# A change to a kernel

A Trainium2 kernel in raw Bass. Each change is traced through the code before it is run; then its result is given, and at the end why.

## The inputs

From the reference program:

~~~python
D_MODEL = 2048
BATCH = 1
SEQ = 256
DEPTH = 1
DEC_BATCH = 8
DEC_SEQ = 4
PAST_LEN = 2048
PAGE_SIZE = 128
RET_HEADS = 4
RET_DK = 256
RET_DV = 512
RET_CHUNK = 128
ROPE_BASE = 10000.0
RET_QK = RET_HEADS * RET_DK
RET_V = RET_HEADS * RET_DV
RWKV_HEADS = 16
RWKV_N = 64
RWKV_W = RWKV_HEADS * RWKV_N
DECAY_LORA = 64
AAA_LORA = 64
GATE_LORA = 160
SHIFT_W = 3 * RWKV_W + DECAY_LORA + AAA_LORA + GATE_LORA
D_FF = 5632
NORM_EPS = 1e-6
GN_EPS_RET = 1e-6
GN_EPS_RWKV = 64e-5
PROJ_W = 2 * RET_QK + 2 * RET_V + SHIFT_W + 2 * D_MODEL
Z_SPLITS = (RET_QK, 2 * RET_QK, 2 * RET_QK + RET_V, 2 * RET_QK + 2 * RET_V,
            2 * RET_QK + 2 * RET_V + SHIFT_W, 2 * RET_QK + 2 * RET_V + SHIFT_W + D_MODEL)
S_SPLITS = (RWKV_W, 2 * RWKV_W, 3 * RWKV_W, 3 * RWKV_W + DECAY_LORA, 3 * RWKV_W + DECAY_LORA + AAA_LORA)
kernel_name = "retention_rwkv7_gated_macaron_step"
_drawn_inputs = setup_inputs
def setup_inputs(seed: int = 0) -> dict:
    key = jax.random.key(seed)
    ks = jax.random.split(key, 32)
    f32 = jnp.float32
    L = DEPTH
    D = D_MODEL
    def nrm(k, shape, s):
        return jax.random.normal(k, shape, f32) * s
    return {
        "x_prompt": nrm(ks[0], (BATCH, SEQ, D), 1.0),
        "x_sample": nrm(ks[1], (DEC_BATCH, DEC_SEQ, D), 1.0),
        "state_ret": nrm(ks[2], (L, DEC_BATCH, RET_HEADS, RET_DK, RET_DV), 0.3),
        "state_rwkv": nrm(ks[3], (L, DEC_BATCH, RWKV_HEADS, RWKV_N, RWKV_N), 0.3),
        "state_shift": nrm(ks[4], (L, DEC_BATCH, SHIFT_W), 1.0),
        "norm_ffn1": 1.0 + nrm(ks[5], (L, D), 0.05),
        "ffn1_w_gu": nrm(ks[6], (L, D, 2 * D_FF), D ** -0.5),
        "ffn1_w_down": nrm(ks[7], (L, D_FF, D), D_FF ** -0.5),
        "norm_mix": 1.0 + nrm(ks[8], (L, D), 0.05),
        "w_in": nrm(ks[9], (L, D, PROJ_W), D ** -0.5),
        "w_ret_o": nrm(ks[10], (L, RET_V, D), RET_V ** -0.5),
        "rwkv_mu": jax.random.uniform(ks[11], (L, SHIFT_W), f32),
        "rwkv_w0": jax.random.uniform(ks[12], (L, RWKV_W), f32, -4.0, 0.0),
        "rwkv_w_up": nrm(ks[13], (L, DECAY_LORA, RWKV_W), 0.5 * DECAY_LORA ** -0.5),
        "rwkv_a0": nrm(ks[14], (L, RWKV_W), 0.5),
        "rwkv_a_up": nrm(ks[15], (L, AAA_LORA, RWKV_W), AAA_LORA ** -0.5),
        "rwkv_g_up": nrm(ks[16], (L, GATE_LORA, RWKV_W), GATE_LORA ** -0.5),
        "rwkv_k_k": 0.85 + nrm(ks[17], (L, RWKV_W), 0.05),
        "rwkv_k_a": 1.0 + nrm(ks[18], (L, RWKV_W), 0.05),
        "rwkv_r_k": nrm(ks[19], (L, RWKV_HEADS, RWKV_N), 0.1),
        "rwkv_ln_w": 1.0 + nrm(ks[20], (L, RWKV_W), 0.05),
        "rwkv_ln_b": nrm(ks[21], (L, RWKV_W), 0.01),
        "w_rwkv_o": nrm(ks[22], (L, RWKV_W, D), RWKV_W ** -0.5),
        "w_out": nrm(ks[23], (L, D, D), D ** -0.5),
        "norm_ffn2": 1.0 + nrm(ks[24], (L, D), 0.05),
        "ffn2_w_gu": nrm(ks[25], (L, D, 2 * D_FF), D ** -0.5),
        "ffn2_w_down": nrm(ks[26], (L, D_FF, D), D_FF ** -0.5),
        "norm_final": 1.0 + nrm(ks[27], (D,), 0.05),
    }
def setup_inputs(seed=0):
    import zlib
    import numpy as np
    out = dict(_drawn_inputs(seed))
    spreads = {}
    factors = {'rwkv_ln_w': 4.606, 'rwkv_ln_b': 25.687, 'norm_ffn2': 3.068}
    for name, (base, spread) in spreads.items():
        noise = np.random.default_rng([zlib.crc32(name.encode()), seed]).standard_normal(out[name].shape)
        drawn = base * np.exp(spread * noise) if base else spread * noise
        out[name] = __import__('jax').numpy.asarray(drawn.astype(out[name].dtype))
    for name, factor in factors.items():
        out[name] = (out[name] * factor).astype(out[name].dtype)
    return out
~~~

## The kernel

This version passes the check below. Parts that the changes do not touch are left out, as marked.

~~~python
from contextlib import ExitStack
import numpy as np
import concourse.bass as bass
from concourse import mybir
F32, F32R = mybir.dt.float32, mybir.dt.float32r
ALU, ACT = mybir.AluOpType, mybir.ActivationFunctionType
P = 128
D = 2048
KT = D // P
FF = 5632
HALF = FF // 2
HT = HALF // P
SEQ, SB, ST = 256, 8, 4
NS = SB * ST
# ... lines 15 to 17 left out
RW = 1024
PAIRS = RW // P
N = 64
CH = 64
BLK = 2048
EPS = 1e-6
GN_EPS = 64e-5
KAPPA = float(np.exp(np.float32(-0.5)))
GATE1 = 160 - P
PP = 3 * P + 8
C_W0, C_A0, C_KK, C_KA, C_RK, C_LNW, C_LNB, C_OKA = (3 * P + n for n in range(8))
SHP = 3 * SB + 3
RC = 384 + NS + SB * NS + 11 + NS
C_QD = 384 + NS
C_KD = C_QD + SB * NS
C_KA0, C_KB0, C_KS, C_V1, C_V2, C_K1, C_K2 = (C_KD + n for n in (2, 4, 6, 7, 8, 9, 10))
C_FOLD = C_KD + 11
# ... lines 35 to 41 stand in the diff
GATE_BLOCKS = 2 * GATE_PAIRS
PARTS = 16
LINES, APART, LOW_APART = 256, 144, 48
LOW_AT = (3, 10)
FIRST_MIX = (2, 5, 8, 11, 14)
RET_PE = ("turned", "scores", "cross0", "kv_s00", "kv_s01", "o_prompt", "kv0", "kv1", "cross1", "kv_s10", "kv_s11", "o_turned",
          "norm")
RET_ACT = ("v_out", "k_out", "v_s_out", "k_s_out", "o_s0", "o_prompt_out", "state0", "state1", "squared", "root")
RET_DVE = ("gathered", "q_owned", "masked", "v_parts", "k_owned", "o_s_added", "o_sample_back", "summed", "done")
EACH_PE = ("lora", "kk_sum", "bonus", "turned", "prods", "prods_s")
EACH_ACT = ("up_high", "square", "gates", "exps", "root", "rk_high", "turned_s", "turned_out")
EACH_DVE = ("up_low", "square_low", "summed", "kk_max", "rk", "rk_low", "abk", "bonus", "masked", "masked_s")
RW_PE = tuple(f"{n}{q}" for q in range(2) for n in EACH_PE) + ("x1", "nv") + tuple(
    f"{w}{s}" for s in LEVELS for w in ("y", "d")) + (
    "gh", "upd0", "u_s", "u1", "upd1", "u2", "upd2", "u_s_turned", "u3", "upd3", "upd_s", "out", "out_s", "mean", "var")
RW_ACT = tuple(f"{n}0" for n in EACH_ACT) + ("eye",) + tuple(f"{n}1" for n in EACH_ACT) + ("nv_out",) + tuple(f"y_out{s}" for s in LEVELS) + (
    "h_out", "us_out", "y_out", "y_high", "y_square", "y_root")
RW_DVE = tuple(f"{n}{q}" for q in range(2) for n in EACH_DVE) + ("x1", "xt1") + tuple(
    f"{x}{s}" for s in LEVELS[:-1] for x in ("xm", "x")) + (f"x{LEVELS[-1]}",) + (
    "u0", "s1", "u1", "s2", "u2", "s3", "u_s", "u3", "s4", "s_add", "s_s", "y", "y_low", "centred", "y_square_low", "done")
RW_POOL = ("lm1", "lm2", "lm4", "v_own") + tuple(f"lm{s}" for s in LEVELS[2:]) + ("u_own",)
RET_GAPS = (("turned", 2.0), ("scores", 3.2), ("kv_s0", 0.8), ("kv_s1", 2.2), ("kv_s2", 2.2), ("kv1", 6.9),
            ("kv_s3", 0.8), ("kv_s4", 2.1), ("kv_s5", 1.3), ("o_turned", 1.7), ("summed", 1.4), ("norm", 0.6))
EACH_GAPS = (("lora", 2.8), ("kk_sum", 3.6), ("kk_root", 4.2), ("kk_exps", 1.6), ("kk_bonus", 1.5), ("turned", 1.7))
RW_GAPS = (("prods_s0", 2.1), ("prods_s1", 4), ("x1", 2.2), ("y2", 0.9), ("d2", 0.9), ("y4", 0.9), ("d4", 0.9), ("y8", 0.9),
           ("d8", 0.9), ("y16", 0.9), ("d16", 0.9), ("y32", 0.9), ("d32", 0.6), ("gh", 1.2), ("upd0", 0.5), ("u1", 0.6), ("upd1", 0.8),
           ("u2", 0.6), ("upd2", 0.8), ("u3", 0.6), ("upd3", 0.6), ("upd_s", 1.2), ("out", 1.8), ("mean", 2.9), ("var", 1))
def each(q):
    return tuple((f"rw_{n}{q}", w) for n, w in EACH_GAPS) + (("rw_" + RW_GAPS[q][0], RW_GAPS[q][1]),)
GAPS = tuple(("ret_" + n, w) for n, w in RET_GAPS) + each(0) + each(1) + tuple(("rw_" + n, w) for n, w in RW_GAPS[2:])
def parts(blocks):
    total, seen, out = sum(w for _, w in GAPS), 0, {}
    for name, w in GAPS:
        first = round(PARTS * blocks * seen / total)
        seen += w
        out[name] = range(first, round(PARTS * blocks * seen / total))
    return out
def last_block(j):
    return 2 * j + 1 if j < 8 else 8 + j
def build(nc, d):
    with ExitStack() as ctx:
        place = [-(-nc.sbuf_base // 32) * 32]
        def sb(name, shape, dt=F32, at=None):
            size = int(np.prod(shape[1:])) * 4
            offset = place[0] if at is None else at
            if at is None:
                place[0] += -(-size // 32) * 32
            return nc.alloc_sbuf_tensor_at("sb_" + name, list(shape), dt, offset=offset)
        def sem(name):
            return ctx.enter_context(nc.semaphore(name))
        psum = ctx.enter_context(nc.psum_tensor("psum", [P, 8, 512], F32))
        raw = sb("raw", [P, 2, BLK])
        weights_at = place[0]
        w_hi = sb("w_hi", [P, 2, BLK], F32R)
        def align(apart):
            place[0] += (weights_at + apart // 32 * 32 - place[0]) % LINES
        def halves_of(name, tiles, at=None):
            if at is None:
                align(APART)
            ahead = APART % 32 // 4
# ... lines 102 to 109 stand in the diff
        own = sb("own", [P, SB])
        h_hi, h_lo = halves_of("h", KT)
        gains = sb("gains", [P, 4, KT])
        mean_w = sb("mean_w", [P, P])
        head_w = sb("head_w", [P, P], F32R)
        ident = sb("ident", [P, P])
        arena = place[0]
        x = sb("x", [P, KT, T])
        g_hi, g_lo = halves_of("g", HT)
        gate = sb("gate", [P, 2, T])
        prod = sb("prod", [P, 2, T])
        sq = sb("sq", [P, 2, T])
        sum_sq = sb("sum_sq", [P, 2, T])
        scale = sb("scale", [P, T])
        align(APART)
        xg_at = place[0]
        xg_hi, xg_lo = halves_of("xg", KT)
# ... lines 127 to 138 left out
        fold3 = sb("fold3", [P, 3 * NS], at=qk_at + 32 * T + 4 * P)
# ... lines 140 to 145 left out
        levels_m = sb("levels_m", [P, 1 + len(LEVELS), CH])
        tri = sb("tri", [P, 2, CH])
        tri_s = sb("tri_s", [P, 2, CH])
        eye = sb("eye", [P, CH])
        run_m = sb("run_m", [P, T])
# ... lines 151 to 156 left out
        mp = sb("mp", [P, NB, 4, CH])
        lm_at = place[0]
        lm = sb("lm", [P, NB, CH])
        xm_at = place[0]
        xm = sb("xm", [P, NB, CH])
        xt = sb("xt", [P, NB, CH])
# ... lines 163 to 188 left out
        ym = sb("ym", [P, NB, CH])
        nv = sb("nv", [P, NB, CH])
# ... lines 191 to 195 left out
        v_own = sb("v_own", [P, SB, N])
# ... lines 197 to 199 left out
        u_own = sb("u_own", [P, SB, N], at=xm_at)
# ... lines 201 to 220 left out
        assert place[0] <= temps + 2 * 4 * NB * CH
# ... lines 222 to 282 left out
        rw_pe, rw_act, rw_dve, rw_pool = sem("rw_pe"), sem("rw_act"), sem("rw_dve"), sem("rw_pool")
# ... lines 284 to 374 left out
        def _(sp):
# ... lines 376 to 378 left out
            def run(ph, times, src, widths, begun=0):
                def body(i):
                    for j, cols in enumerate(widths):
# ... lines 382 to 443 left out
        def _(pe):
# ... lines 445 to 486 left out
            def mean(r):
                def run():
                    if r == 0:
                        pe.wait_ge(loaded, 16 * LOADS)
# ... lines 491 to 527 left out
            def projections(i):
                for n in range(MIX_BLOCKS):
                    for q in range(PARTS):
                        if n == 2 and q == 0:
                            pe.wait_ge(mix_loaded, 16 * MIX_LOADS)
                            pe.wait_ge(strips_out, 1)
                            pe.matmul(psum[0:3 * GATE1, 5, 0:T], fold3[:, :], rot[:, 0, :], start=True, stop=True).then_inc(strips_joined, 1)
# ... lines 535 to 557 left out
                def step(mm):
                    mm.then_inc(ret_pe, 1)
                def after(s, steps, name):
                    pe.wait_ge(s, at(steps, name, h))
# ... lines 562 to 636 left out
                update(1, 0)
                weave("ret_kv_s4")
                pe.wait_ge(s_new, h * SB + 6)
                pe.sem_inc(parted, 1)
                update(1, 1)
                weave("ret_kv_s5")
                pe.wait_ge(s_new, h * SB + 7)
                for m in range(VT):
                    mm = pe.matmul(psum[:, 4, m * NS:(m + 1) * NS], o_s[:, m * P:(m + 1) * P], rc[:, C_FOLD:RC], start=True, stop=True)
                step(mm)
                weave("ret_o_turned")
                weave("ret_summed")
                after(ret_dve, RET_DVE, "summed")
                step(pe.matmul(psum[:, 7, 0:T], mean_w[:, :], o_sq[:, 0, :], start=True, stop=True))
                weave("ret_norm")
            halves = (slice(0, 64), slice(64, P))
            across = ((halves[0], halves[1]), (halves[1], halves[0]))
# ... lines 654 to 659 stand in the diff
                def after(s, steps, name):
                    pe.wait_ge(s, at(steps, name, i))
                def mixed(q):
                    if q:
                        after(rw_dve, RW_DVE, "masked_s0")
                    after(rw_dve, RW_DVE, f"up_low{q}")
                    triple = ((up_hi, lora_hi), (up_hi, lora_lo), (up_lo, lora_hi))
                    for n, (up, low) in enumerate(triple):
                        for v, bank in ((halves[0], 4), (halves[1], 5)):
                            pe.matmul(psum[:, bank, 0:T], up[v, 0, :], low[v, 0, :], start=(n == 0), stop=(n == 2))
                    for n, (up, low) in enumerate(triple):
                        pe.matmul(psum[:, 6, 0:T], up[:, 1, :], low[:, 1, :], start=(n == 0), stop=False)
                    step(pe.matmul(psum[:, 6, 0:T], up_hi[0:3 * GATE1, 2, :], lora_3[:, :], start=False, stop=True))
                    weave(f"rw_lora{q}")
                    if q == 0:
                        pe.wait_ge(ret_act, at(RET_ACT, "root", i))
                    after(rw_dve, RW_DVE, f"square_low{q}")
# ... lines 677 to 701 left out
                    for tt in range(2):
                        for n, s in enumerate((bc, kc)):
# ... lines 704 to 717 left out
                    for n, s in enumerate((bc, kc)):
# ... lines 719 to 726 left out
                after(rw_pool, RW_POOL, "lm1")
                pe.sem_inc(parted, 1)
                for t in range(NB):
                    for v in halves:
                        even = ident[v, v].rearrange("p (b two) -> p b two", two=2)[:, :, 0]
                        mm = pe.matmul(psum[v, 5, t * 32:(t + 1) * 32], lm[v, t, :], even, start=True, stop=True)
                    if t:
                        for v, w in across:
                            odd = lm[v, t, :].rearrange("p (b two) -> p b two", two=2)[:, :, 1]
                            mm = pe.matmul(psum[w, 7, t * 32:(t + 1) * 32], ident[v, v], odd, start=True, stop=True)
                step(mm)
                for t in range(1, NB):
                    q, hd, tt = (t - 1) // 4, (t - 1) // 2 % 2, (t - 1) % 2
                    for v in halves:
                        pe.matmul(psum[v, 4, (t - 1) * N:t * N], mp[v, t, 2, :], tok[v, q, tt, 3, halves[hd]],
                                  start=True, stop=True)
                for v in halves:
                    mm = pe.matmul(psum[v, 6, 0:N], mp[v, 0, 2, :], tok_s[v, 3, :], start=True, stop=True)
                step(mm)
                weave("rw_x1")
                after(rw_act, RW_ACT, "eye")
                before = "x1", "xt1"
                for s in LEVELS:
                    after(rw_pool, RW_POOL, f"lm{s}")
                    after(rw_dve, RW_DVE, before[0])
                    if s == 2:
                        after(rw_act, RW_ACT, "nv_out")
# ... lines 754 to 763 stand in the diff
                    after(rw_act, RW_ACT, f"y_out{s}")
                    pe.sem_inc(parted, 1)
# ... lines 766 to 773 stand in the diff
                    step(mm)
                    weave(f"rw_d{s}")
                    before = f"xm{s}", f"x{s}"
                after(rw_dve, RW_DVE, f"x{LEVELS[-1]}")
                pe.sem_inc(parted, 1)
                for q in range(2):
                    for hd in range(2):
                        for tt in range(2):
                            t = 1 + 4 * q + 2 * hd + tt
                            c = (2 * q + tt) * CH
                            for v in halves:
                                pe.matmul(psum[v, 4 + hd, c:c + CH], xt[v, t, :], nv[v, t, :], start=(q == 0 and tt == 0),
                                          stop=False, skip_group_check=True)
                for q in range(2):
                    v = halves[q]
                    pe.matmul(psum[v, 4, 256:256 + N], xt[v, 0, :], nv[v, 0, :], start=False, stop=False, skip_group_check=True)
                for q in range(2):
                    for tt in range(2):
                        for hd, h in order:
                            t = 1 + 4 * q + 2 * hd + tt
                            c = (2 * q + tt) * CH
                            pe.matmul(psum[halves[hd], 6 + h, c:c + CH], tok[halves[h], q, tt, 0, halves[hd]],
                                      xt[halves[h], t, :], start=True, stop=True, skip_group_check=True)
                for hd, q in order:
                    mm = pe.matmul(psum[halves[hd], 6 + q, 256:256 + NS], tok_s[halves[q], 0, :],
                                   xt[halves[q], 0, hd * NS:(hd + 1) * NS], start=True, stop=True, skip_group_check=True)
# ... lines 800 to 848 left out
                after(rw_pool, RW_POOL, "u_own")
                pe.sem_inc(parted, 1)
                for n, right in ((1, u_own), (2, v_own)):
# ... lines 852 to 900 left out
            pe.wait_ge(mix_loaded, 16 * MIX_LOADS)
# ... lines 902 to 925 left out
        def _(act):
# ... lines 927 to 939 left out
            def root_begins():
                act.activation(first_root[:, :], eps_c[:, 0:1], ACT.Sqrt)
            def root(r):
                act.wait_ge(mean_made, r + 1)
                act.activation(scale[:, :], psum[:, 4, 0:T], ACT.Sqrt, bias=eps_c[:, 0:1]).then_inc(root_made, 1)
# ... lines 945 to 962 left out
            act.activation(first_root[:, :], eps_c[:, 0:1], ACT.Copy)
# ... lines 964 to 1049 left out
            act.wait_ge(mix_loaded, 16 * MIX_LOADS)
# ... lines 1051 to 1089 left out
            def retention(h, weave):
                def step(ins):
                    ins.then_inc(ret_act, 1)
                def after(s, steps, name):
                    act.wait_ge(s, at(steps, name, h))
# ... lines 1095 to 1148 left out
                step(act.activation(r_scale[:, :], psum[:, 7, 0:T], ACT.Sqrt, bias=eps_c[:, 0:1], scale=float(D // DV)))
# ... lines 1150 to 1156 left out
            def rwkv(i, weave, final=False):
                def step(ins):
                    ins.then_inc(rw_act, 1)
                def after(s, steps, name):
                    act.wait_ge(s, at(steps, name, i))
                def mixed(q):
# ... lines 1163 to 1185 left out
                        units_free_of_retention(act, i)
                    after(rw_pe, RW_PE, f"turned{q}")
                    r = slice(64 * q, 64 * q + 64)
                    step(act.activation(tok_s[r, :, :].rearrange("p a n -> p (a n)"), psum[r, 6, 0:4 * N], ACT.Copy))
                    step(act.activation(tok[:, q, :, :, :].rearrange("p a b c -> p a (b c)"), psum[:, 4:6, :], ACT.Copy))
                    weave(f"rw_turned{q}")
                    if not q:
                        ch.do(act.activation(xm[:, :, :], eye[:, :].unsqueeze(1).broadcast_to([P, NB, CH]), ACT.Copy), wait=False)
                        step(act.activation(xt[:, 1:NB, :], eye[:, :].unsqueeze(1).broadcast_to([P, NB - 1, CH]), ACT.Copy))
                    if not q:
                        act.wait_ge(pp_landed[1], i * 32 + 32)
                        after(rw_dve, RW_DVE, "masked0")
                        step(act.activation(up_hi[:, :, :], pp2[:, 1, 0:3 * P].rearrange("p (a m) -> p a m", m=P), ACT.Copy))
                    weave(f"rw_prods_s{q}")
                for q in range(2):
                    mixed(q)
                after(rw_pe, RW_PE, "nv")
# ... lines 1203 to 1216 stand in the diff
                    weave(f"rw_d{s}")
                ch.do(act.activation(hs[:, :, 1, :], ar[:, :, 1, SEQ:T], ACT.Copy), wait=False)
                after(rw_pe, RW_PE, "gh")
                ch.do(act.activation(hs[:, :, 0, :], psum[:, 6:8, 256:256 + NS], ACT.Copy), wait=False)
                step(act.activation(hT[:, :, :, :].rearrange("p a b c -> p a (b c)"), psum[:, 6:8, 0:256], ACT.Copy))
                weave("rw_gh")
                after(rw_pe, RW_PE, "u_s")
                for q in range(2):
                    ins = act.activation(us[:, q, :, :].rearrange("p a (b t) -> p b a t", t=ST),
                                         psum[:, 7, 320 + 64 * q:384 + 64 * q].rearrange("p (b a t) -> p b a t", a=2, t=ST), ACT.Copy)
                    step(ins) if q else ch.do(ins, wait=False)
                for name in ("upd0", "u1", "upd1", "u2", "upd2", "u3", "upd3", "upd_s"):
                    weave("rw_" + name)
                after(rw_pe, RW_PE, "out")
                for h in range(2):
                    dst = ysb[:, :, 0:SEQ].rearrange("p q (a h t) -> p h q a t", a=2, h=2)[:, h]
                    ins = act.activation(dst, psum[:, 6 + h, 0:256].rearrange("p (q a t) -> p q a t", q=2, a=2), ACT.Copy)
# ... lines 1234 to 1242 left out
                step(act.activation(y_rms[:, :, :], psum[:, 4:6, 0:T], ACT.Sqrt, bias=eps_c[:, 1:2]))
# ... lines 1244 to 1294 left out
        def _(dve):
# ... lines 1296 to 1314 left out
            do(dve.memset(eps_c[:, 0:1], EPS), wait=False)
            do(dve.memset(eps_c[:, 1:2], GN_EPS))
# ... lines 1317 to 1328 left out
            def add_first_squares(pairs):
                for k in pairs:
                    dve.wait_ge(first_squares, k + 1)
                    to = first_sq[:, 0:2, :] if k == 1 else sum_sq[:, :, :]
                    do(dve.tensor_tensor(sum_sq[:, :, :], to, first_sq[:, 2 * k:2 * k + 2, :], ALU.add))
            def feed(n):
                for f in range(2):
# ... lines 1336 to 1387 left out
                    if f == 0:
                        add(4, 8, bd, gd, DOWN, 0.5, following=ffn[n][1][0][0])
                    else:
                        add(4, 8, bd, gd, DOWN, 0.5, 2 * n + 1, None if n else lora_ph[0])
            def twice(v):
                return v[:, :].unsqueeze(1).broadcast_to([P, 2, T])
            def add(times, per, b, g, cols, factor, r=None, following=None):
                def take(i, j):
# ... lines 1396 to 1400 left out
                    do(dve.scalar_tensor_tensor(out=x[:, pr, :], in0=psum[:, s:s + 2, 0:T], scalar=factor, in1=x[:, pr, :],
                                                op0=ALU.mult, op1=ALU.add))
# ... lines 1403 to 1407 left out
                def take_squares(i, j):
# ... lines 1409 to 1416 left out
                    do(dve.tensor_tensor(sum_sq[:, :, :], sum_sq[:, :, :], sq[:, :, :], ALU.add))
# ... lines 1418 to 1457 left out
            def shift(out, tmp, z, mu):
# ... lines 1459 to 1462 left out
                do(dve.scalar_tensor_tensor(out=out[:, 0:SEQ], in0=tmp[:, 0:SEQ], scalar=mu, in1=z[:, 1:1 + SEQ],
                                            op0=ALU.mult, op1=ALU.add), wait=False)
                do(dve.scalar_tensor_tensor(out=oq, in0=tq, scalar=mu, in1=zq[:, :, 1:], op0=ALU.mult, op1=ALU.add))
# ... lines 1466 to 1516 left out
            dve.wait_ge(mix_loaded, 16 * MIX_LOADS)
# ... lines 1518 to 1540 left out
            def rotate(i, ph, j):
# ... lines 1542 to 1554 left out
                do(dve.tensor_tensor(qk[:, 2 * (j - 3) + 1, :], rot[:, 0, :], rot[:, 1, :], ALU.add))
# ... lines 1556 to 1562 left out
            def shift_pair(i, q, a):
                z = zs[:, a, q, :]
                do(dve.tensor_copy(samples(z[:, 1 + SEQ:])[:, :, 0], shp[:, q, a * SB:(a + 1) * SB]))
                shift(rkv2[:, q, a, :], rot[:, a % 2, :], z, shp[:, q, 3 * SB + a:3 * SB + a + 1])
# ... lines 1567 to 1586 left out
            def retention(h, weave):
                def after(s, steps, name):
                    dve.wait_ge(s, at(steps, name, h))
                def step(ins):
                    ins.then_inc(ret_dve, 1)
# ... lines 1592 to 1603 left out
                step(dve.scalar_tensor_tensor(out=sc_3[:, :], in0=scores[:, 384:384 + NS], scalar=rc[:, C_K2:C_K2 + 1],
                                              in1=sc_3[:, :].bitcast(F32), op0=ALU.mult, op1=ALU.add))
                after(ret_act, RET_ACT, "v_s_out")
                step(dve.scalar_tensor_tensor(out=v_3[:, :], in0=psum[:, 5, :], scalar=rc[:, C_V2:C_V2 + 1],
                                              in1=v_3[:, :].bitcast(F32), op0=ALU.mult, op1=ALU.add))
                after(ret_act, RET_ACT, "k_s_out")
                for half in range(2):
                    ins = dve.scalar_tensor_tensor(out=k_own[:, half, :], in0=psum[:, 4, 0:DK],
                                                   scalar=rc[:, C_KB0 + half:C_KB0 + half + 1],
                                                   in1=k_own[:, half, :].bitcast(F32), op0=ALU.mult, op1=ALU.add)
                    step(ins) if half else do(ins, wait=False)
                weave("ret_scores")
                def states(half, e):
                    after(ret_pe, RET_PE, f"kv_s{half}{e}")
                    for pr in range(2):
                        u = 2 * e + pr
                        dve.scalar_tensor_tensor(out=s_ret[:, u, :, :], in0=s_ret[:, u, :, :], scalar=rc[:, C_KS:C_KS + 1],
                                                 in1=psum[:, 4 + 2 * pr:6 + 2 * pr, :], op0=ALU.mult, op1=ALU.add).then_inc(s_new, 1)
# ... lines 1622 to 1628 left out
                step(dve.tensor_tensor(o_s[:, :], o_s[:, :], psum[:, 6, :], ALU.add))
# ... lines 1630 to 1638 left out
                do(dve.tensor_tensor(o_sq[:, 0:2, :], o_sq[:, 0:2, :], o_sq[:, 2:4, :], ALU.add))
                step(dve.tensor_tensor(o_sq[:, 0, :], o_sq[:, 0, :], o_sq[:, 1, :], ALU.add))
# ... lines 1641 to 1652 left out
            def retention_low(n):
                for k in range(3 * n, min(3 * n + 3, RH * VT)):
                    dve.wait_ge(o_hi, k + 1)
                    dve.tensor_tensor(or_lo[:, k, :], o_ret[:, k, :], or_hi[:, k, :].bitcast(F32), ALU.subtract).then_inc(o_lo, 1)
            def rwkv(i, weave, final=False):
                def after(s, steps, name):
                    dve.wait_ge(s, at(steps, name, i))
                def step(ins):
                    ins.then_inc(rw_dve, 1)
                def mul(out, a, b, wait=True):
                    do(dve.tensor_tensor(out, a, b, ALU.mult), wait=wait)
                def mixed(q):
# ... lines 1665 to 1668 left out
                    do(dve.tensor_scalar(c(C_OKA), c(C_KA), -1.0, 1.0, ALU.mult, ALU.add), wait=False)
# ... lines 1670 to 1672 left out
                    do(dve.tensor_tensor_scan(csum[:, 0, :], run_m[:, :], wa[:, 0, :], 0.0, ALU.mult, ALU.add))
# ... lines 1674 to 1680 left out
                    do(dve.tensor_scalar(k2[:, :], wa[:, 1, :], c(C_KA), c(C_OKA), ALU.mult, ALU.add))
# ... lines 1682 to 1708 left out
                    t2 = tri[:, :, :].rearrange("p a i -> p (a i)").unsqueeze(1).broadcast_to([P, 4, 2 * CH])
# ... lines 1710 to 1716 left out
                    step(dve.tensor_tensor(mp[r, 0, :, :].rearrange("p (n a) i -> p n (a i)", a=2),
                                           psum[r, 4, 0:4 * CH].rearrange("p (n i) -> p n i", n=2),
                                           tri_s[r, :, :].rearrange("p a i -> p (a i)").unsqueeze(1).broadcast_to([64, 2, 2 * CH]),
                                           ALU.mult))
                    if not q:
                        up_low(1, i)
                    weave(f"rw_prods_s{q}")
                for q in range(2):
                    mixed(q)
                after(rw_pool, RW_POOL, "lm1")
                do(dve.tensor_tensor(xt[:, 0, :], lm[:, 0, :], eye[:, :], ALU.add), wait=False)
                after(rw_act, RW_ACT, "eye")
                after(rw_pe, RW_PE, "x1")
                ev = xm[:, :, :].rearrange("p q (b two) -> p q b two", two=2)[:, :, :, 0]
                step(dve.tensor_tensor(ev, ev, psum[:, 5, 0:32 * NB].rearrange("p (q b) -> p q b", q=NB), ALU.add))
                od = xt[:, 1:NB, :].rearrange("p q (b two) -> p q b two", two=2)[:, :, :, 1]
                step(dve.tensor_tensor(od, od, psum[:, 7, 32:32 * NB].rearrange("p (q b) -> p q b", q=NB - 1), ALU.add))
# ... lines 1734 to 1744 stand in the diff
                        x2 = xm[:, 1:NB, :].rearrange("p q (b two s) -> p q b two s", two=2, s=s)[:, :, :, 0]
# ... lines 1746 to 1752 stand in the diff
                    retention_low(len(LEVELS))
                else:
                    shift_pair(i + 1, 1, 2)
                after(rw_pe, RW_PE, "gh")
                def take_u(n):
                    tt, h = divmod(n, 2)
                    r = slice(64 * h, 64 * h + 64)
                    step(dve.tensor_copy(um[r, tt, :, :, :],
                                         psum[r, 4:6, 0:256].rearrange("p d (q a i) -> p d q a i", q=2, a=2)[:, :, :, tt]))
                take_u(0)
                weave("rw_gh")
                for n in range(1, 5):
                    after(rw_pe, RW_PE, f"upd{n - 1}")
                    new = psum[:, 6 + (n - 1) % 2, 0:2 * N].rearrange("p (q i) -> p q i", q=2)
                    if n > 1:
                        do(dve.tensor_tensor(stt[:, :, :], new, st[:, n - 2, :, :], ALU.add))
                        new = stt[:, :, :]
# ... lines 1770 to 1783 left out
                step(dve.tensor_tensor(s0, s0, psum[:, 4:6, :], ALU.add))
# ... lines 1785 to 1789 left out
                do(dve.tensor_tensor(ysb[:, :, SEQ:T], psum[:, 6:8, 256:256 + NS], us[:, :, 1, :], ALU.add), wait=False)
                after(rw_pe, RW_PE, "out_s")
                step(dve.tensor_tensor(ysb[:, :, CH:SEQ], ysb[:, :, CH:SEQ],
                                       psum[:, 4, :].rearrange("p (q t) -> p q t", q=2)[:, :, CH:SEQ], ALU.add))
# ... lines 1794 to 1812 left out
                for q in range(2):
                    do(dve.scalar_tensor_tensor(out=yc[:, q, :], in0=yc[:, q, :], scalar=pp2[:, q, C_LNB:C_LNB + 1],
                                                in1=bonus[:, q, :], op0=ALU.add, op1=ALU.add), wait=(q == 1))
# ... lines 1816 to 1832 left out
            for a in range(3):
                for q in range(2):
                    shift_pair(0, q, a)
# ... lines 1836 to 1840 left out
            def product(i, j, n):
# ... lines 1842 to 1854 left out
                if n:
                    dve.tensor_tensor(prod_m[:, :, :], prod_m[:, :, :], part[:, pr, :], ALU.add).then_inc(merged, 1)
# ... lines 1857 to 1876 left out
            product(PAIRS // 2 - 1, 1, 0)
            split(0, rw_o_ph[0] + 1)
            for n in range(PAIRS):
                product(n // 2, n % 2, 1)
                split(0, rw_o_ph[0] + n + 2)
                merged_rest(n // 2, n % 2)
            add(4, 4, *w_out_ph, BLK, 1.0, 2, ffn[1][0][0][0])
            feed(1)
            inverse_root(3)
            dve.wait_ge(gained, 4 * KT)
            for n in range(KT // 2):
                pr = slice(2 * n, 2 * n + 2)
                dve.tensor_tensor(x[:, pr, :], x[:, pr, :], twice(scale), ALU.mult).then_inc(normed, 1)
        @block.gpsimd
        def _(pool):
            for dst, src in ((mean_w, "mean_w"), (ident, "ident")):
                pool.dma_start(dst[:], d[src]).then_inc(loaded, 16)
# ... lines 1894 to 1900 stand in the diff
            pool.wait_ge(last_made, 1)
            pool.dma_start(d["last_lora"], last[:, 0:3, :]).then_inc(last_sent, 16)
            pool.wait_ge(mix_loaded, 16 * MIX_LOADS)
            pool.wait_ge(lora_made, 1)
            pool.wait_ge(used, mix_ph[0] + 6)
            mixed_in(pool, 0, 3)
            def move(dst, src, done):
                pool.sem_inc(parted, 1)
                pool.dma_start(dst, src).then_inc(done, 16)
            def bring_pair(i, q, p):
                move(pp2[:, q, :], d["pp"][p], pp_landed[q])
                move(s0_2[:, q, :, :], d["s0"][p], pp_landed[q])
            def bring_pairs(i):
                pool.wait_ge(rw_dve, at(RW_DVE, "done", i))
                for q in range(2):
                    pool.wait_ge(ws_sent[q], i * 16 + 16)
                    bring_pair(i + 1, q, i * 2 + (q + 2))
# ... lines 1918 to 1921 left out
            def mix_step(i, final=False):
# ... lines 1923 to 1927 left out
                    for s in wp_sent:
                        pool.wait_ge(s, i * 16)
                    bring(i, 0)
                    bring_pairs(i - 1)
                for bb in range(SLOTS, SB):
                    bring(i, bb)
                for e in range(2):
                    pool.wait_ge(ret_act, at(RET_ACT, f"state{e}", i))
                    move(d["ret_p"][i, e], s_out[:, e, :], rp_sent)
                units_free_of_retention(pool, i)
                for n, s in enumerate((1,) + LEVELS):
                    if s == 1:
                        pool.wait_ge(rw_dve, at(RW_DVE, "masked_s1", i))
                    elif s == 2:
                        pool.wait_ge(rw_dve, at(RW_DVE, "x1", i))
                    else:
                        pool.wait_ge(rw_pe, at(RW_PE, f"y{s // 2}", i))
                    t = 0 if s <= 2 else 1
                    pool.tensor_tensor(lm[:, t:NB, :], mp[:, t:NB, 0, :],
                                       levels_m[:, n, :].unsqueeze(1).broadcast_to([P, NB - t, CH]), ALU.mult).then_inc(rw_pool, 1)
                    if s == 4:
                        pool.tensor_tensor(v_own[:, :, :], tok_s[:, 3, :].unsqueeze(1).broadcast_to([P, SB, N]),
                                           own[:, :].unsqueeze(2).broadcast_to([P, SB, N]), ALU.mult).then_inc(rw_pool, 1)
                if not final:
                    pool.wait_ge(rw_pe, at(RW_PE, "gh", i))
                    move(rc[:, :], d["rc"][i + 1], rc_landed)
                pool.wait_ge(rw_dve, at(RW_DVE, "u_s", i))
                pool.tensor_tensor(u_own[:, :, :], um_s[:, :].unsqueeze(1).broadcast_to([P, SB, N]),
                                   own[:, :].unsqueeze(2).broadcast_to([P, SB, N]), ALU.mult).then_inc(rw_pool, 1)
                if not final:
                    pool.wait_ge(last_made, i + 3)
                    move(d["last"][i + 1], last[:, :, :], last_sent)
                    move(shp[:, :, :], d["shp"][i + 2], shp_landed)
                pool.wait_ge(rw_dve, at(RW_DVE, "s4", i))
                for q in range(2):
                    move(d["rwkv_p"][i * 2 + q], st[:, 3, q, :], wp_sent[q])
                pool.wait_ge(rw_dve, at(RW_DVE, "s_s", i))
                for q in range(2):
                    move(d["rwkv_s"][i * 2 + q], s0_2[:, q, :, :], ws_sent[q])
            move(rc[:, :], d["rc"][0], rc_landed)
# ... lines 1968 to 1972 left out
            pool.wait_ge(last_made, 2)
            move(d["last"][0], last[:, :, :], last_sent)
            move(shp[:, :, :], d["shp"][1], shp_landed)
            for i in range(RH):
                mix_step(i, i == RH - 1)
            mixing_over(pool)
            pool.wait_ge(spilled, 16)
            for k in range(KT // 2):
                pool.wait_ge(used, w_out_ph[0] + 2 * k - 2)
                if k:
                    pool.wait_ge(x_back, 16 * k)
                pool.dma_start(x[:, 2 * k:2 * k + 2, :], d["spill"][:, 2 * k:2 * k + 2, :]).then_inc(x_back, 16)
def consts():
    f = np.float32
    i = np.arange(P)
    j, i = np.meshgrid(i, i, indexing="ij")
    jc, ic = j[:, :CH] % CH, i[:, :CH]
# ... lines 1990 to 1995 stand in the diff
    run[SEQ::ST] = 0
    half = DK // 2
    inv = (f(1.0) / (f(10000.0) ** np.linspace(0.0, 1.0, half, dtype=f))).astype(f)
    pos = np.concatenate([np.arange(SEQ), 2048 + np.tile(np.arange(ST), SB)]).astype(f)
    ang = (inv[:, None] * pos[None, :]).astype(f)
    rc = np.zeros((RH, P, RC))
    for h in range(RH):
        lg = np.log(1.0 - 2.0 ** (-5.0 - h))
        row, col = np.arange(P)[:, None], np.arange(384)[None, :]
        rc[h, :, :384] = np.where(col >= row, np.exp(lg * np.maximum(col - row, 0)), 0)
        row, col = np.arange(P), np.arange(NS)[None, :]
        part_of, token = row // 8 % 4, row // 32 * 8 + row % 8
        half_of, tok = token // ST % 2, token[:, None]
        rc[h, :, 384:416] = np.where((tok // ST == col // ST) & (tok <= col) & (part_of < 3)[:, None],
                                     np.exp(lg * np.maximum(col - tok, 0)), 0)
        of = np.arange(NS)[None, :] // ST == (np.arange(SB) % SLOTS * 2 + np.arange(SB) // SLOTS)[:, None]
        rc[h, :, C_QD:C_KD] = (of * np.exp(lg * (np.arange(NS) % ST + 1))).reshape(-1)
        rc[h, :, C_KD] = np.exp(lg * (SEQ - 1 - np.arange(P)))
        rc[h, :, C_KD + 1] = np.exp(lg * (P - 1 - np.arange(P)))
        to_end = np.exp(lg * (ST - 1 - np.arange(P) % ST))
        for n in range(2):
            rc[h, :, C_KA0 + n] = to_end * (half_of == n) * np.array([1, 1, -1, 0])[part_of]
            rc[h, :, C_KB0 + n] = to_end * (half_of == n) * (part_of == 2)
        rc[h, :, C_KS] = np.exp(lg * ST)
        rc[h, :, C_V1], rc[h, :, C_V2] = np.where(part_of == 1, -1, 1), part_of == 1
        rc[h, :, C_K1], rc[h, :, C_K2] = np.where(part_of == 2, -1, 1), part_of == 2
# ... lines 2022 to 2028 stand in the diff
def kernel(**inputs):
    import concourse.bacc as bacc
    from concourse.bass_utils import run_bass_kernel_spmd
    a = {k: np.asarray(v) for k, v in inputs.items()}
    def columns(w, widths, blocks):
        k, m = w.shape
        u = w.reshape(k // P, P, m // widths, widths).transpose(2, 1, 0, 3)
        return u.reshape(m // widths, P, blocks, -1).transpose(0, 2, 1, 3)
    def gate_up(w):
        w = w[0].reshape(D, 2, 2, HALF)
        out = np.stack([np.concatenate([columns(w[:, n, f], 2 * P, 2) for n in range(2)], 1) for f in range(2)])
        return out
    def down(w):
        w = w[0].reshape(2, HALF, D)
        return np.stack([columns(w[f], 2 * P, 4).reshape(4, 8, P, -1) for f in range(2)])
    w_in = a["w_in"][0]
# ... lines 2045 to 2093 left out
    gains = np.stack([tiles(a[n].reshape(-1)) for n in ("norm_ffn1", "norm_mix", "norm_ffn2", "norm_final")], 1)
    s_ret = a["state_ret"][0].reshape(2, 2, 2, RH, P, 2, DV).transpose(3, 2, 5, 0, 4, 1, 6).reshape(RH, SB, P, 2, DV)
    s_rw = a["state_rwkv"][0].reshape(SB, PAIRS, 2, N, N).transpose(1, 2, 4, 0, 3).reshape(PAIRS, P, SB, N)
    arrays = dict(
        x=tiles(x), gu1=gate_up(a["ffn1_w_gu"]), gu2=gate_up(a["ffn2_w_gu"]), down1=down(a["ffn1_w_down"]),
        down2=down(a["ffn2_w_down"]), w_lora=w_lora, w_lora2=w_lora2, w_mix=np.stack(mix), w_gates=w_gates, w_ro=w_ro, w_wo=w_wo,
# ... lines 2100 to 2127 left out
~~~

## The check

Each version is built for the chip and then run in the instruction-level simulator with its race detector on. The run must end, and the outputs must be finite and agree with the reference within bounds. A version can fail by a data race, a semaphore race, a deadlock, NaN or inf, wrong values, a read of memory that it has not written, or a refusal by the build. The simulator fills memory that was never written with NaN and refuses most reads of bytes that still belong to an earlier tile.

## Change 1, to the kernel above

~~~diff
--- before.py
+++ after.py
@@ -35,7 +35,7 @@
 LEVELS = (2, 4, 8, 16, 32)
 NB = 9
 SLOTS = 4
-LOADS, MIX_LOADS = 2, 10
+LOADS, MIX_LOADS = 2, 11
 IDLE = 10
 MIX_BLOCKS, MIX_PAIRS = 18, 10
 GATE_PAIRS = 2 * D // (2 * P)
@@ -102,8 +102,9 @@
             both = sb(name, [P, ahead + 2 * tiles * T], F32R, at=at)
             both = both[:, ahead:].rearrange("p (k two t) -> p k two t", two=2, t=T)
             return both[:, :, 0, :], both[:, :, 1, :]
-        eps_c = sb("eps_c", [P, 3])
+        eps_c = sb("eps_c", [P, 3 + len(LEVELS)])
         first_root = eps_c[:, 2:3]
+        even_rows = eps_c[:, 3:]
         align(LOW_APART)
         w_lo = sb("w_lo", [P, LOW_APART % 32 // 4 + 2 * BLK], F32R)
         w_lo = w_lo[:, LOW_APART % 32 // 4:].rearrange("p (slot c) -> p slot c", slot=2)
@@ -654,6 +655,8 @@
             order = ((0, 0), (1, 1), (0, 1), (1, 0))
             def quarter(q, hd):
                 return slice(NS * (2 * q + hd), NS * (2 * q + hd + 1))
+            def even_blocks(v, s):
+                return v.rearrange("p (b two s) -> p b two s", two=2, s=s)[:, :, 0, :]
             def rwkv(i, weave):
                 def step(mm):
                     mm.then_inc(rw_pe, 1)
@@ -754,10 +757,10 @@
                     pe.sem_inc(parted, 1)
                     if s == 2:
                         for v in halves:
-                            pe.matmul(psum[v, 4, 512 - CH:512], lm[v, 0, :], xm[v, 0, :], start=True, stop=True)
+                            pe.matmul(psum[v, 5, 0:32], lm[v, 0, :], even_blocks(xm[v, 0, :], s), start=True, stop=True)
                     for t in range(1, NB):
                         for v, w in across:
-                            mm = pe.matmul(psum[w, 5, (t - 1) * CH:t * CH], lm[v, t, :], xm[v, t, :], start=True, stop=True)
+                            mm = pe.matmul(psum[w, 5, t * 32:(t + 1) * 32], lm[v, t, :], even_blocks(xm[v, t, :], s), start=True, stop=True)
                     step(mm)
                     weave(f"rw_y{s}")
                     after(rw_dve, RW_DVE, before[1])
@@ -766,8 +769,7 @@
                     for t in range(0 if s == 2 else 1, NB):
                         if t and s < 32:
                             for v, w in across:
-                                y1 = ym[v, t, :].rearrange("p (b two s) -> p b two s", two=2, s=s)[:, :, 0, :]
-                                pe.matmul(psum[w, 6, t * 32:(t + 1) * 32], xt[v, t, :], y1, start=True, stop=True)
+                                pe.matmul(psum[w, 6, t * 32:(t + 1) * 32], xt[v, t, :], even_blocks(ym[v, t, :], s), start=True, stop=True)
                         for v in halves:
                             x2 = xt[v, t, :].rearrange("p (b two s) -> p b two s", two=2, s=s)[:, :, 1, :]
                             mm = pe.matmul(psum[v, 7, t * 32:(t + 1) * 32], ym[v, t, :], x2, start=True, stop=True)
@@ -1203,14 +1205,14 @@
                 ch.do(act.activation(nv[:, 1:NB, :].rearrange("p a b -> p (a b)"), psum[:, 4, :], ACT.Copy), wait=False)
                 step(act.activation(nv[:, 0, :], psum[:, 6, 0:N], ACT.Copy))
                 weave("rw_x1")
-                flat = psum[:, 4:6, :].rearrange("p a b -> p (a b)")
                 if final:
                     act.wait_ge(ret_dve, at(RET_DVE, "done", i))
                     retention_high(0)
                 for level, s in enumerate(LEVELS):
                     after(rw_pe, RW_PE, f"y{s}")
                     n = 0 if s == 2 else 1
-                    step(act.activation(ym[:, n:NB, :].rearrange("p a b -> p (a b)"), flat[:, 512 - CH + n * CH:1024], ACT.Copy))
+                    y1 = ym[:, n:NB, :].rearrange("p q (b two s) -> p q b two s", two=2, s=s)[:, :, :, 0]
+                    step(act.activation(y1, psum[:, 5, 32 * n:32 * NB].rearrange("p (q b s) -> p q b s", q=NB - n, s=s), ACT.Copy))
                     weave(f"rw_y{s}")
                     if final:
                         retention_high(level + 1)
@@ -1734,11 +1736,11 @@
                 if not final:
                     shifts_begin(i + 1)
                 weave("rw_x1")
-                for n, s in enumerate(LEVELS):
+                for level, s in enumerate(LEVELS):
                     if final:
-                        retention_low(n)
+                        retention_low(level)
                     else:
-                        shift_pair(i + 1, n % 2, n // 2)
+                        shift_pair(i + 1, level % 2, level // 2)
                     weave(f"rw_y{s}")
                     after(rw_pe, RW_PE, f"d{s}")
                     if s < 32:
@@ -1746,7 +1748,8 @@
                         step(dve.tensor_tensor(x2, x2, psum[:, 6, 32:32 * NB].rearrange("p (q b s) -> p q b s", q=NB - 1, s=s), ALU.add))
                     n = 0 if s == 2 else 1
                     x2 = xt[:, n:NB, :].rearrange("p q (b two s) -> p q b two s", two=2, s=s)[:, :, :, 1]
-                    step(dve.tensor_tensor(x2, x2, psum[:, 7, 32 * n:32 * NB].rearrange("p (q b s) -> p q b s", q=NB - n, s=s), ALU.add))
+                    step(dve.scalar_tensor_tensor(out=x2, in0=psum[:, 7, 32 * n:32 * NB].rearrange("p (q b s) -> p q b s", q=NB - n, s=s),
+                                                  scalar=even_rows[:, level:level + 1], in1=x2, op0=ALU.mult, op1=ALU.add))
                     after(rw_dve, RW_DVE, f"x{s}")
                     weave(f"rw_d{s}")
                 if final:
@@ -1894,7 +1897,8 @@
             pool.wait_ge(used, lora_ph[0])
             pool.dma_start(lora_w[:], d["w_lora2"]).then_inc(lora_landed, 16)
             for dst, src in ((head_raw, "head_w"), (lpk, "lpk"), (trig, "trig"), (levels_m, "levels_m"), (tri, "tri"), (tri_s, "tri_s"), (eye, "eye"),
-                             (own, "own"), (run_m, "run_m"), (fold3, "fold3")):
+                             (own, "own"), (run_m, "run_m"), (fold3, "fold3"),
+                             (even_rows, "even_rows")):
                 pool.dma_start(dst[:], d[src]).then_inc(mix_loaded, 16)
             pool.wait_ge(normed_lo, KT)
             pool.dma_start(d["spill"], x[:, :, :]).then_inc(spilled, 16)
@@ -1990,6 +1994,7 @@
     tri = np.stack([jc < ic, jc <= ic], 1)
     lev = np.stack([(jc // (2 * s) == ic // (2 * s)) & (jc % (2 * s) < s) & (ic % (2 * s) >= s)
                     for s in (1,) + LEVELS], 1)
+    even_rows = np.stack([np.arange(P) % (2 * s) < s for s in LEVELS], 1)
     one = jc // ST == ic // ST
     run = np.ones(T)
     run[:SEQ:CH] = 0
@@ -2022,7 +2027,7 @@
         rc[h, :, C_FOLD:] = np.arange(P)[:, None] % NS == np.arange(NS)[None, :]
     return {k: np.ascontiguousarray(v, dtype=f) for k, v in dict(
         mean_w=np.full((P, P), 1.0 / D), head_w=(j // N == i // N) / N, ident=np.eye(P),
-        tri=tri, levels_m=lev, tri_s=np.stack([one & (jc < ic), one & (jc <= ic)], 1), eye=jc == ic,
+        tri=tri, levels_m=lev, even_rows=even_rows, tri_s=np.stack([one & (jc < ic), one & (jc <= ic)], 1), eye=jc == ic,
         own=np.arange(P)[:, None] % NS // ST == np.arange(SB)[None, :],
         fold3=np.arange(P)[:, None] % NS == np.arange(3 * NS)[None, :] % NS,
         run_m=np.tile(run, (P, 1)), trig=np.stack([np.cos(ang), np.sin(ang)], 1), rc=rc).items()}
~~~

### Trace

1. The diff, in order.
 - `MIX_LOADS` goes from 10 to 11.
 - `eps_c` grows to [P, 8], and `even_rows = eps_c[:, 3:]` is a view of columns 3 to 7.
 - A PE helper `even_blocks` selects the even s-wide blocks of a 64-wide row.
 - The y matmuls write only bank 5, 32 columns per tile. Bank 4 is no longer used there.
 - The psum 6 product uses the helper with the same pattern as before.
 - ACT drops `flat` and copies bank 5 into the even blocks of `ym` only.
 - DVE renames its loop variable to `level`. The last add becomes `scalar_tensor_tensor` with `even_rows` as a per-partition factor.
 - Pool adds one DMA into `even_rows`.
 - `consts` makes and returns `even_rows`.

2. Does the count agree with the DMAs? The list holds head_raw, lpk, trig, levels_m, tri, tri_s, eye (7), then own, run_m, fold3 (10), then even_rows (11). Each adds 16, so the total is 176. Every printed wait on `mix_loaded` uses `16 * MIX_LOADS` = 176, and no partial count is waited for.

3. Space for `eps_c`. Before, 3 * 4 = 12 bytes were rounded to 32. Now 8 * 4 = 32 bytes round to 32. `place[0]` moves by the same amount, so no address shifts and the `align` calls land as before. The DMA writes bytes 12 to 31. The memsets write columns 0 and 1, and ACT writes `first_root`, column 2. These are disjoint. DVE executes `dve.wait_ge(mix_loaded, 16 * MIX_LOADS)` before its mixing code, so the first read of `even_rows` follows the load.

4. Source shape. `np.stack` of five length-128 vectors on axis 1 gives [128, 5], cast to f32 by `np.ascontiguousarray(v, dtype=f)`. The destination is [P, 5]. The name is in the returned dict. How that dict becomes `d` is in left-out lines.

5. Does restricting y to even columns lose anything? `lm` at level s is nonzero only for row j in an even block and column i in the odd block of the same 2s group. As lhsT it gives out[m, n] = sum over k of lm[k, m] * xm[k, n], with k even and m odd. `xm` at that level is block diagonal at width s: it starts as eye, x1 fills pairs, and each level fills the next width. So an even k reaches only an even n. The odd columns of Y were zero, and nothing is lost.

6. PSUM ranges. Tile t = 0 writes `psum[v, 5, 0:32]` on its own half. Tiles 1 to 8 write 32 to 288 on the crossed half. At s = 2 all 288 columns are written on both halves. At s = 4 to 32, columns 32 to 288 are written and ACT reads from `32 * n` with n = 1. The moving pattern has 64 / (2s) * s = 32 elements at every level: 16 by 2, 8 by 4, down to 1 by 32. Each matmul has start and stop both true, so clearing a zero region destroys no open sum.

7. Is bank 5 free at y2? It holds the x1 product, read by the DVE step `x1`. PE waits `after(rw_dve, RW_DVE, before[0])` with before[0] = "x1". At y4 the wait is on xm2. That DVE step follows d2, whose matmuls come after PE's wait on `y_out2`, so ACT's read of bank 5 is over. The same chain holds at y32 through xm16. The `nv_out` wait remains, though bank 4 is no longer written at y2. Step counts per engine stay the same: one y step, one y_out, one xm and one x.

8. ACT copy shapes. The destination is `ym[:, n:NB, :]` as p q b s, at s = 2 [128, 9, 16, 2]. The source 0:288 splits into q = 9, b = 16, s = 2. At s = 4 it is [128, 8, 8, 4] on both sides, and at s = 32 [128, 8, 1, 32]. ACT reads PSUM and writes SBUF f32, which is legal. `flat` has no remaining printed use.

9. What do the odd columns of `ym` now hold? `ym[v, t, :]` is still the full 64-column stationary operand for bank 7. Odd columns of `ym` become odd output rows, times x2. These rows now carry whatever lay in those bytes. The DVE mask multiplies by 1 where p % (2s) < s, which keeps even-block rows and turns the others to 0. For s = 2, rows 0, 1, 4, 5 are kept. Partitions 64 to 127 have the same phase because 64 is a multiple of 2s. A finite value times 0 gives 0, so the result equals the earlier one.

10. Can the stale bytes be NaN or unwritten? 0 times NaN stays NaN, so this decides the outcome. The assert `place[0] <= temps + 2 * 4 * NB * CH` allows 4608 bytes, exactly the size of `ym` plus `nv`. This suggests that the temporaries of `mixed` overlay both, and 4608 is four [P, T] f32 rows. Those would be written with finite values before every x1. The lines that set `temps` and place `ym` are left out. After level 2, odd columns hold temporaries or older y values, all finite. Magnitudes such as exp of a 64-step sum with rate at most 0.61 reach about 1e17, far below the f32 limit.

11. Is the stale read ordered? PE already read the full `ym` at this place, so later overwrites were already held behind it. The earlier temporaries' writers in DVE and ACT precede the DVE `x1` and ACT `y_out2` steps that PE waits for.

12. Operands of the new DVE op. in0 is PSUM, in1 and out are the same SBUF view elementwise, and the scalar is a [P, 1] SBUF pointer. Only one tensor comes from PSUM. All start at partition 0, so no quadrants differ.

13. Pattern rank. The view has three free dims, and the Trainium skill says the three 3-D pattern layout has no immediate, so a form with a scalar may have less room. The q step of 64 equals (64 / 2s) * 2s, so q and b fold into one dim of step 2s. The PSUM side is contiguous. Folded, both need at most two free dims. Whether the builder folds them is not printed, so this stays a residual build risk.

14. DVE and PE order at x: `after(rw_dve, RW_DVE, f"x{s}")` still follows the step.

15. Nothing found closes against the version. The riskiest access is the full-width read of `ym` with stale odd columns. The mask `scalar=even_rows[:, level:level + 1]` closes it, provided the overlaid bytes are finite, as the `temps` assert suggests. The remaining doubts are NaN from unwritten bytes and the pattern rank of the new op. The forecast is a pass.

Verdict before the run: it passes the check (chance of passing: 76 in 100).

### Result

The version failed with a data race.

~~~text
PsumBankConflict: PSUM bank conflict (core 0): PE WRITE(psum) and the earlier PE WRITE(psum) both use PSUM bank 5, partitions 64-95, and nothing orders them: the earlier instruction is PE instruction #8222 and engine PE is only synchronized with PE instructions through #8199. PSUM collision: two Tensor Engine matmuls from different row tiles (stationary operands at SBUF partitions 64 and 0, tiling mode 64x64) write the same PSUM bank quadrant (partitions 64-127 and 64-127) without ordering. The PE array runs different row tiles of one tiling mode concurrently; on trn2 this is NRT error 1004 (PSUM_COLLISION) at 4 or more fp32 columns per matmul and silently wrong sums at 1-2 columns.
Prior Instruction I-5699 :  PE Matmult out=[dt.float32@psum_set+264704:[[4096, 64], [1, 32]]] in=[dt.float32@sb_xm_91_set+36864:[[576, 64], [4, 16], [1, 2]], dt.float32@sb_lm_90_set+36864:[[576, 64], [1, 64]]] start_tensor_calc=True stop_tensor_calc=True tile_size=(64, 64) tile_position=(64, 64) 
Current Instruction I-5700 :  PE Matmult out=[dt.float32@psum_set+264736:[[4096, 64], [1, 32]]] in=[dt.float32@sb_xm_91_set+64:[[576, 64], [4, 16], [1, 2]], dt.float32@sb_lm_90_set+64:[[576, 64], [1, 64]]] start_tensor_calc=True stop_tensor_calc=True tile_size=(64, 64) tile_position=(0, 64) 
~~~

## Trying a fix

I-5699, PE instruction #8222, is the s = 2 product of tile t = 0 for halves[1]: `lm[v, 0, :]` starts at partition 64 and writes `psum[v, 5, 0:32]` on partitions 64-127. I-5700 is t = 1 through `across`: its operand starts at partition 0 and writes columns 32:64 of the same bank and partitions. PE is ordered only through #8199. The second `across` product meets t = 0's other product likewise on partitions 0-63. Before the change t = 0 wrote bank 4, so moving it to `psum[v, 5, 0:32]` set this off. A repair must separate the straight and crossed products. Columns 480:512 of bank 4 touch bank 5's first columns, so one ACT copy still reads both, and the `nv_out` wait already frees bank 4. The other printed level products are straight or crossed throughout a bank.

~~~diff
--- before.py
+++ after.py
@@ -758,8 +758,8 @@
                     if s == 2:
                         for v in halves:
-                            pe.matmul(psum[v, 5, 0:32], lm[v, 0, :], even_blocks(xm[v, 0, :], s), start=True, stop=True)
+                            pe.matmul(psum[v, 4, 480:512], lm[v, 0, :], even_blocks(xm[v, 0, :], s), start=True, stop=True)
                     for t in range(1, NB):
                         for v, w in across:
-                            mm = pe.matmul(psum[w, 5, t * 32:(t + 1) * 32], lm[v, t, :], even_blocks(xm[v, t, :], s), start=True, stop=True)
+                            mm = pe.matmul(psum[w, 5, (t - 1) * 32:t * 32], lm[v, t, :], even_blocks(xm[v, t, :], s), start=True, stop=True)
                     step(mm)
                     weave(f"rw_y{s}")
@@ -1213,5 +1213,6 @@
                     n = 0 if s == 2 else 1
                     y1 = ym[:, n:NB, :].rearrange("p q (b two s) -> p q b two s", two=2, s=s)[:, :, :, 0]
-                    step(act.activation(y1, psum[:, 5, 32 * n:32 * NB].rearrange("p (q b s) -> p q b s", q=NB - n, s=s), ACT.Copy))
+                    flat = psum[:, 4:6, :].rearrange("p a b -> p (a b)")
+                    step(act.activation(y1, flat[:, 480 + 32 * n:480 + 32 * NB].rearrange("p (q b s) -> p q b s", q=NB - n, s=s), ACT.Copy))
                     weave(f"rw_y{s}")
                     if final:
~~~

Bank 4 now takes only straight products and bank 5 only crossed ones, so no quadrant gets both row tiles. ACT reads flat columns 480:768 at s = 2 and 512:768 later: 288 and 256 columns, matching nine and eight tiles. No count or SBUF address changes. The likely hidden fault is a NaN or unwritten byte in the odd columns of `ym`, which rests on left-out lines; the mask cannot clear NaN. That doubt outweighs the copy's wider span. Chance of passing: 84 in 100.

The patched version read memory that it had not written, or went out of bounds.

~~~text
RuntimeError: Attempt to read data for sbuf tensor sb_ym_111 (id: 68) accessed memory that's potentially conflicting with
  - sb_wa_97 (line 89, 
~~~

### A second try, on top of the first

The bank conflict no longer shows; a second fault that it hid now does. The message, cut after line 89, says that a read of `sb_ym_111` meets bytes that still belong to `sb_wa_97`. The reader is likely PE's bank 7 product at s = 2, whose stationary operand `ym[v, t, :]` takes all 64 columns. The change made ACT write only the even blocks: 0, 1, 4, 5 and so on. Columns 2, 3, 6, 7 stay with the overlaid `wa`, and `even_rows` masks the product only after the read. A repair can write these 32 columns per tile through `ym` in every `rwkv`, after the temporaries end. ACT at s = 2 is the place: it wrote them there originally, and `y_out2` already orders PE. Later levels find every column written.

~~~diff
--- before.py
+++ after.py
@@ -1214,5 +1214,9 @@
                     y1 = ym[:, n:NB, :].rearrange("p q (b two s) -> p q b two s", two=2, s=s)[:, :, :, 0]
                     flat = psum[:, 4:6, :].rearrange("p a b -> p (a b)")
-                    step(act.activation(y1, flat[:, 480 + 32 * n:480 + 32 * NB].rearrange("p (q b s) -> p q b s", q=NB - n, s=s), ACT.Copy))
+                    src = flat[:, 480 + 32 * n:480 + 32 * NB].rearrange("p (q b s) -> p q b s", q=NB - n, s=s)
+                    if s == 2:
+                        odd = ym[:, :, :].rearrange("p q (b two s) -> p q b two s", two=2, s=s)[:, :, :, 1]
+                        ch.do(act.activation(odd, src, ACT.Copy), wait=False)
+                    step(act.activation(y1, src, ACT.Copy))
                     weave(f"rw_y{s}")
                     if final:
~~~

Two copies of the same finite 288 columns fill all 576 columns of `ym` before the `y_out2` increment. Odd output rows become finite and `even_rows` zeroes them. The step count is unchanged; the extra `ch.do` with `wait=False` followed by `step` repeats the printed `nv` form, so PE should be ordered behind both. Remaining risks are the left-out body of `ch.do` and the first use of the masked add. Both look smaller than the fault removed. Chance of passing: 87 in 100.

The patched version passed the check.

The run confirms the patched version, which was not run on a chip. The patch removes both reported faults. For the second it may only quiet the check: where the bytes left by `wa` are finite, `even_rows` turns the rows made from them to 0 without the added copy. That they are finite, where `wa` overlays `ym`, and that the reader is PE's bank 7 product all rest on left-out lines or on the cut part of the message. It gives up part of the narrowing: at `s == 2` ACT writes the odd blocks again. The last run does not test the two copies apart. Clearing `ym` once per `rwkv`, after the temporaries end, would be another way. "bank 5 only crossed ones" holds for the y products; the x1 product writes bank 5 straight, and PE's wait on the DVE step `x1` stands between it and them.

## Why change 1 failed

The deciding rule is in the message and on the Trainium skill's PSUM page: different row tiles of one tiling mode run concurrently and must not write one bank × quadrant unordered. Disjoint columns do not help. Before the change tile 0 went to bank 4, and in the y products each half of bank 5 received writes only from the opposite row tile.

The second fault has its own rule: the simulator refuses most reads of bytes that still belong to an earlier tile, and a mask applied to the product comes after that read. Before the change ACT wrote all of `ym` at level 2, which gave the bytes to `ym` first.

A chip would be harmed by the first: the page measured error 1004 at 4 or more fp32 columns, and these matmuls write 32.

The trace in hindsight. Step 6 is the first miss. It wrote that tile 0 writes "on its own half" and tiles 1 to 8 "on the crossed half", then tested only column ranges, element counts, start flags and open sums. Step 7 asked whether DVE and ACT had released bank 5, never whether PE collides with PE. Step 1 had even noted that bank 4 was no longer used there.

Step 10 is the second. It named the overlay by the temporaries of `mixed`, but asked only whether the bytes were finite, and it was wrong that this "decides the outcome": the run stopped first on the bank conflict. The check also refuses most reads of bytes that still belong to an earlier tile, and the run after the first try stopped on `sb_wa_97`. Finite values were no defence, so step 15's closing of the stale read by the mask fails.

Step 13's doubt about the pattern rank is settled: the patched version built and passed with the masked add. The counts of 11 loads, 288 columns and 4608 bytes hold.

To carry over. When a change moves matmul outputs into another PSUM bank, list for each bank and 32-partition quadrant the stationary operand's start partition of every unordered writer. Two different row tiles there can collide even at disjoint columns. When a change narrows a write, check that every full-width read still finds its bytes written through that tile; a later mask does not excuse the read.
